# Staging of the transposed input at kernel start: the residual accumulator `acc` as landing buffer, a partition-major host layout of `xt`, and first loads spread over three DMA queues

A Trainium2 kernel in Tile, reviewed for correctness before it was run.

## The reference

~~~python
import math
import jax, jax.numpy as jnp
from jax import lax
import numpy as np
D_MODEL = 4096
BATCH = 1
SEQ = 256
DEPTH = 1
CHUNK = 64
W_A = 4096
H_A = 16
BW_A = W_A // H_A
CONV_W = 4
LRU_C = 8.0
W_B = 4096
G_B = 16
DG_B = W_B // G_B
SPATIAL = 128
MIX = W_A + W_B
IN_COLS = 2 * W_A + 3 * W_B
EPS = 1e-6
kernel_name = "hybrid_rglru_gmlp_parallel_heads"
def rmsnorm(x, g):
    xf = x.astype(jnp.float32)
    y = xf * lax.rsqrt(jnp.mean(xf * xf, axis=-1, keepdims=True) + EPS)
    return (y * g.astype(jnp.float32)).astype(x.dtype)
def layernorm_f32(x, g, b):
    xf = x.astype(jnp.float32)
    mu = jnp.mean(xf, axis=-1, keepdims=True)
    var = jnp.mean(jnp.square(xf - mu), axis=-1, keepdims=True)
    return (xf - mu) * lax.rsqrt(var + EPS) * g.astype(jnp.float32) + b.astype(jnp.float32)
def causal_depthwise_conv(x, w, b):
    S = x.shape[1]
    xp = jnp.pad(x, ((0, 0), (CONV_W - 1, 0), (0, 0)))
    y = b
    for k in range(CONV_W):
        y = y + xp[:, k:k + S, :] * w[k]
    return y
def rg_lru(x, w_a, b_a, w_x, b_x, lam):
    B, S, _ = x.shape
    xh = x.reshape(B, S, H_A, BW_A)
    r = jax.nn.sigmoid(jnp.einsum('bshi,hij->bshj', xh, w_a) + b_a).reshape(B, S, W_A)
    i = jax.nn.sigmoid(jnp.einsum('bshi,hij->bshj', xh, w_x) + b_x).reshape(B, S, W_A)
    log_a = -LRU_C * r.astype(jnp.float32) * jax.nn.softplus(-lam.astype(jnp.float32))
    a = jnp.exp(log_a)
    inp = jnp.sqrt(-jnp.expm1(2.0 * log_a)) * (i.astype(jnp.float32) * x.astype(jnp.float32))
    def combine(left, right):
        a_l, b_l = left
        a_r, b_r = right
        return a_l * a_r, a_r * b_l + b_r
    _, h = lax.associative_scan(combine, (a, inp), axis=1)
    return h.astype(x.dtype)
def spatial_gating(u, v, ln_g, ln_b, w_sp, b_sp):
    B, S, _ = v.shape
    n = S // SPATIAL
    vn = layernorm_f32(v, ln_g, ln_b).reshape(B, n, SPATIAL, G_B, DG_B)
    blk = jnp.arange(SPATIAL) // CHUNK
    mask = (blk[None, :] <= blk[:, None]).astype(jnp.float32)
    ws = w_sp.astype(jnp.float32) * mask
    s = jnp.einsum('gij,bnjgd->bnigd', ws, vn) + b_sp.astype(jnp.float32).T[None, None, :, :, None]
    return (u.astype(jnp.float32) * s.reshape(B, S, W_B)).astype(u.dtype)
def setup_inputs(seed: int = 0) -> dict:
    key = jax.random.key(seed)
    ks = jax.random.split(key, 16)
    f32 = jnp.float32
    x = jax.random.normal(ks[0], (BATCH, SEQ, D_MODEL), f32)
    norm_g = 1.0 + 0.1 * jax.random.normal(ks[1], (DEPTH, D_MODEL), f32)
    w_in = jax.random.normal(ks[2], (DEPTH, D_MODEL, IN_COLS), f32) * D_MODEL ** -0.5
    conv_w = jax.random.normal(ks[3], (DEPTH, CONV_W, W_A), f32) * CONV_W ** -0.5
    conv_b = 0.01 * jax.random.normal(ks[4], (DEPTH, W_A), f32)
    w_gate_a = jax.random.normal(ks[5], (DEPTH, H_A, BW_A, BW_A), f32) * BW_A ** -0.5
    b_gate_a = 0.01 * jax.random.normal(ks[6], (DEPTH, H_A, BW_A), f32)
    w_gate_x = jax.random.normal(ks[7], (DEPTH, H_A, BW_A, BW_A), f32) * BW_A ** -0.5
    b_gate_x = 0.01 * jax.random.normal(ks[8], (DEPTH, H_A, BW_A), f32)
    u0 = jax.random.uniform(ks[9], (DEPTH, W_A), f32, minval=0.9, maxval=0.999)
    a0 = u0 ** (1.0 / LRU_C)
    lru_lambda = jnp.log(a0) - jnp.log1p(-a0)
    ln_v_g = 1.0 + 0.1 * jax.random.normal(ks[10], (DEPTH, W_B), f32)
    ln_v_b = 0.01 * jax.random.normal(ks[11], (DEPTH, W_B), f32)
    w_spatial = 0.5 * jax.random.normal(ks[12], (DEPTH, G_B, SPATIAL, SPATIAL), f32) * SPATIAL ** -0.5
    b_spatial = 1.0 + 0.1 * jax.random.normal(ks[13], (DEPTH, G_B, SPATIAL), f32)
    w_out = jax.random.normal(ks[14], (DEPTH, MIX, D_MODEL), f32) * MIX ** -0.5
    final_g = 1.0 + 0.1 * jax.random.normal(ks[15], (D_MODEL,), f32)
    return {"x": x, "norm_g": norm_g, "w_in": w_in, "conv_w": conv_w, "conv_b": conv_b,
            "w_gate_a": w_gate_a, "b_gate_a": b_gate_a, "w_gate_x": w_gate_x, "b_gate_x": b_gate_x,
            "lru_lambda": lru_lambda, "ln_v_g": ln_v_g, "ln_v_b": ln_v_b,
            "w_spatial": w_spatial, "b_spatial": b_spatial, "w_out": w_out, "final_g": final_g}
def reference(x, norm_g, w_in, conv_w, conv_b, w_gate_a, b_gate_a, w_gate_x, b_gate_x,
              lru_lambda, ln_v_g, ln_v_b, w_spatial, b_spatial, w_out, final_g):
    for l in range(DEPTH):
        hn = rmsnorm(x, norm_g[l])
        proj = jnp.einsum('bsd,de->bse', hn, w_in[l])
        xa, ga, u, v, gb = jnp.split(proj, [W_A, 2 * W_A, 2 * W_A + W_B, 2 * W_A + 2 * W_B], axis=-1)
        xa = causal_depthwise_conv(xa, conv_w[l], conv_b[l])
        ya = rg_lru(xa, w_gate_a[l], b_gate_a[l], w_gate_x[l], b_gate_x[l], lru_lambda[l])
        yb = spatial_gating(jax.nn.gelu(u, approximate=False), jax.nn.gelu(v, approximate=False),
                            ln_v_g[l], ln_v_b[l], w_spatial[l], b_spatial[l])
        mixed = jnp.concatenate([ya * jax.nn.silu(ga), yb * jax.nn.silu(gb)], axis=-1)
        x = x + jnp.einsum('bse,ed->bsd', mixed, w_out[l])
    return rmsnorm(x, final_g)
_drawn_inputs = setup_inputs
def setup_inputs(seed=0):
    import zlib
    import numpy as np
    out = dict(_drawn_inputs(seed))
    spreads = {}
    factors = {'conv_b': 3.766, 'b_gate_a': 64.0, 'b_gate_x': 64.0, 'ln_v_g': 5.115, 'ln_v_b': 58.885}
    for name, (base, spread) in spreads.items():
        noise = np.random.default_rng([zlib.crc32(name.encode()), seed]).standard_normal(out[name].shape)
        drawn = base * np.exp(spread * noise) if base else spread * noise
        out[name] = __import__('jax').numpy.asarray(drawn.astype(out[name].dtype))
    for name, factor in factors.items():
        out[name] = (out[name] * factor).astype(out[name].dtype)
    return out
~~~

## The kernel before

This version passed the check below.

~~~python
from contextlib import ExitStack
import concourse.bass as bass
import concourse.tile as tile
from concourse import mybir
from concourse._compat import with_exitstack
F32 = mybir.dt.float32
F32R = mybir.dt.float32r
AF = mybir.ActivationFunctionType
ALU = mybir.AluOpType
PSUM = bass.MemoryType.PSUM
P = 128
NH = 16
D = 4096
S = 256
KT = D // P
EPS = 1e-6
X_A, G_A, U_T, V_T, G_T = 0, 8, 16, 24, 32
AHEAD = 3
N_G, C_W, C_B, B_A, B_X, LAM = 0, 1, 5, 6, 7, 8
@with_exitstack
def hybrid_trunk(ctx: ExitStack, tc: tile.TileContext, x, xt, par, w_t, w_g, ln_g, ln_b, ws_t, w_o, f_g, out):
    nc = tc.nc
    xt_v = xt.rearrange("(k p) t -> p k t", p=P)
    x_v = x.rearrange("(m p) d -> p m d", p=P)
    out_v = out.rearrange("(m p) d -> p m d", p=P)
    const = ctx.enter_context(tc.tile_pool(name="const", bufs=1))
    wraw = ctx.enter_context(tc.tile_pool(name="wraw", bufs=4))
    whi = ctx.enter_context(tc.tile_pool(name="whi", bufs=AHEAD + 1))
    wlo = ctx.enter_context(tc.tile_pool(name="wlo", bufs=AHEAD + 1))
    mixp = ctx.enter_context(tc.tile_pool(name="mixp", bufs=1))
    pj = ctx.enter_context(tc.tile_pool(name="pj", bufs=2, space=PSUM))
    po = ctx.enter_context(tc.tile_pool(name="po", bufs=4, space=PSUM))
    xctx = ExitStack()
    xpool = xctx.enter_context(tc.tile_pool(name="xpool", bufs=1, side="right"))
    xs = xpool.tile([P, KT, 2, S], F32R, name="xs")
    acc = const.tile([P, 2, D], F32, name="acc")
    prm = const.tile([P, 9 * KT + NH], F32, name="prm")
    rstd_tok = const.tile([P, 2], F32, name="rstd_tok")
    sp4 = const.tile([P, KT], F32, name="sp4")
    nc.scalar.dma_start(prm[:, 0:KT], par[:, 0:KT])
    nc.gpsimd.memset(sp4, 0.0)
    nc.scalar.copy(rstd_tok, sp4[:, 0:2])
    bsp = prm[:, 9 * KT : 9 * KT + NH]
    def prm_col(which, k):
        return prm[:, which * KT + k : which * KT + k + 1]
    def split(hi, lo, src, sub=nc.vector):
        nc.scalar.copy(hi, src)
        sub.tensor_tensor(lo, src, hi.bitcast(F32), op=ALU.subtract)
    gates_in = {X_A + 1: [(6, 0), (10, 1)]}
    for e in range(1, 8):
        gates_in[G_A + e] = [(10, 2 * e), (14, 2 * e + 1)]
    def plan_t(slab):
        keys = []
        for q in range(16):
            keys += [("t", slab, q)] + [("g", h, 0) for at, h in gates_in.get(slab, ()) if at == q]
        return keys
    def plan_o(e):
        return [("o", 2 * e + q, n) for n in range(8) for q in range(2)]
    plan = []
    for e in range(8):
        plan += plan_t(X_A + e) + plan_t(G_A + e) + (plan_o(e - 1) if e else [])
    for n in range(8):
        plan += plan_t(V_T + n) + (plan_o(7) if n == 0 else [])
    for e in range(8):
        plan += plan_t(U_T + e) + plan_t(G_T + e) + (plan_o(8 + e - 1) if e else [])
    plan += [("o", 30, n) for n in range(8)]
    sources = {"t": w_t, "g": w_g, "o": w_o}
    ready, todo = [], []
    issued, done, steps, credit = [0], [0], [0], [0.0]
    def load_split(key, hi_pool, lo_pool, hi_tag, sub=nc.vector):
        shape = [P, 4, S] if key[0] == "g" else [P, 2, 512]
        src = sources[key[0]]
        src = src[key[1]] if key[0] == "g" else src[key[1], key[2]]
        raw = wraw.tile(shape, F32, tag="raw", name="raw")
        hi = hi_pool.tile(shape, F32R, tag=hi_tag + "hi", name="hi")
        lo = lo_pool.tile(shape, F32R, tag=hi_tag + "lo", name="lo")
        nc.sync.dma_start(raw, src)
        split(hi, lo, raw, sub)
        return hi, lo
    def load_x(k, raw):
        nc.scalar.activation(xs[:, k, 0, :], raw, AF.Copy, scale=prm_col(N_G, k))
        nc.vector.scalar_tensor_tensor(
            xs[:, k, 1, :], raw, prm_col(N_G, k), xs[:, k, 0, :].bitcast(F32), op0=ALU.mult, op1=ALU.subtract
        )
    def first_chunk(q):
        raw = xraw.tile([P, 2, S], F32, tag="xraw", name="xraw")
        wr = wraw.tile([P, 2, 512], F32, tag="raw", name="raw")
        hi = whi.tile([P, 2, 512], F32R, tag="hi", name="hi")
        lo = wlo.tile([P, 2, 512], F32R, tag="lo", name="lo")
        for j in range(2):
            nc.sync.dma_start(raw[:, j, :], xt_v[:, 2 * q + j, :])
            nc.sync.dma_start(wr[:, j, :], w_t[X_A, q, :, j, :])
        for j in range(2):
            load_x(2 * q + j, raw[:, j, :])
            split(hi[:, j, :], lo[:, j, :], wr[:, j, :])
        return hi, lo
    def load_chunk(key):
        if key[:2] == ("t", X_A) and key[2] < 2:
            return first_chunk(key[2])
        if key[:2] == ("t", X_A):
            raw = xraw.tile([P, 2, S], F32, tag="xraw", name="xraw")
            nc.sync.dma_start(raw, xt_v[:, 2 * key[2] : 2 * key[2] + 2, :])
            if key[2] == 5:
                nc.sync.dma_start(prm[:, KT:], par[:, KT:])
            for j in range(2):
                load_x(2 * key[2] + j, raw[:, j, :])
        return load_split(key, whi, wlo, "")
    def take(*key):
        assert plan[issued[0] - len(ready)] == key, (plan[issued[0] - len(ready)], key)
        while issued[0] < len(plan) and len(ready) <= AHEAD:
            ready.append(load_chunk(plan[issued[0]]))
            issued[0] += 1
        return ready.pop(0)
    def work(n):
        credit[0] += n
        while credit[0] >= 1 and todo:
            todo.pop(0)()
            done[0] += 1
            credit[0] -= 1
        credit[0] %= 1
    def flush():
        work(len(todo))
    def mark():
        return done[0] + len(todo)
    def reach(m):
        work(max(0, m - done[0]))
    def rsqrt_mean(dst, ssum, pool, n, name):
        w = list(dst.shape)
        var = pool.tile(w, F32, tag="rs_var", name=f"rs_var_{name}")
        y = pool.tile(w, F32, tag="rs_y", name=f"rs_y_{name}")
        nc.vector.tensor_scalar(var, ssum, 1.0 / n, EPS, op0=ALU.mult, op1=ALU.add)
        rsqrt(dst, var, y)
    def rsqrt(dst, var, y):
        nc.scalar.activation(y, var, AF.Sqrt)
        nc.vector.reciprocal(dst, y)
        if var.shape[1] == 1:
            nc.vector.scalar_tensor_tensor(y, dst, var, dst, op0=ALU.mult, op1=ALU.mult)
        else:
            nc.vector.tensor_tensor(y, dst, dst, op=ALU.mult)
            nc.vector.tensor_tensor(y, y, var, op=ALU.mult)
        nc.vector.tensor_scalar(y, y, -0.5, 1.5, op0=ALU.mult, op1=ALU.add)
        nc.vector.tensor_tensor(dst, dst, y, op=ALU.mult)
    actx = ExitStack()
    mixa = actx.enter_context(tc.tile_pool(name="mixa", bufs=1))
    a1 = actx.enter_context(tc.tile_pool(name="a1", bufs=1))
    a2 = actx.enter_context(tc.tile_pool(name="a2", bufs=2))
    head = ExitStack()
    hp = head.enter_context(tc.tile_pool(name="hp", bufs=1))
    xraw = head.enter_context(tc.tile_pool(name="xraw", bufs=3))
    hp2 = head.enter_context(tc.tile_pool(name="hp2", bufs=2))
    ones = hp.tile([P, P], F32, name="ones")
    nc.gpsimd.memset(ones, 1.0)
    warm = po.tile([P, 512], F32, tag="po", name="warm")
    for _ in range(12):
        nc.tensor.matmul(warm[:, 0:P], lhsT=ones, rhs=ones, start=True, stop=True)
    xsq = hp.tile([P, 2, 8], F32, name="xsq")
    def queue_row_scale():
        def square(m, n):
            t = hp.tile([P, 512], F32, tag="junk", name="junk")
            nc.scalar.activation(t, acc[:, m, n * 512 : (n + 1) * 512], AF.Square, accum_out=xsq[:, m, n : n + 1])
        def scale():
            tot = hp.tile([P, 2], F32, name="tot")
            nc.vector.tensor_reduce(tot, xsq, axis=mybir.AxisListType.X, op=ALU.add)
            rsqrt_mean(rstd_tok, tot, hp2, D, "tok")
        for n in range(8):
            for m in range(2):
                todo.append(lambda m=m, n=n: square(m, n))
        todo.append(scale)
    def queue_softplus():
        lam = prm[:, LAM * KT : (LAM + 1) * KT]
        tiles = []
        def first():
            tile4 = hp.tile([P, 4, KT], F32, name="sp")
            tiles.extend(tile4[:, i, :] for i in range(4))
            s, z, z2, pl = tiles
            nc.scalar.activation(s, lam, AF.Abs)
            nc.scalar.activation(s, s, AF.Sigmoid, scale=-1.0)
            nc.vector.tensor_scalar(z, s, -1.0, 2.0, op0=ALU.mult, op1=ALU.add)
            nc.vector.reciprocal(z, z)
            nc.vector.tensor_tensor(z, z, s, op=ALU.mult)
            nc.vector.tensor_tensor(z2, z, z, op=ALU.mult)
            nc.vector.tensor_scalar(pl, z2, 1.0 / 17, 1.0 / 15, op0=ALU.mult, op1=ALU.add)
        def term(c):
            s, z, z2, pl = tiles
            nc.vector.tensor_tensor(pl, pl, z2, op=ALU.mult)
            nc.vector.tensor_scalar(pl, pl, 1.0 / c, None, op0=ALU.add)
        def final():
            s, z, z2, pl = tiles
            nc.vector.tensor_tensor(pl, pl, z, op=ALU.mult)
            nc.vector.tensor_scalar(z, lam, -1.0, 0.0, op0=ALU.mult, op1=ALU.max)
            nc.vector.scalar_tensor_tensor(pl, pl, 2.0, z, op0=ALU.mult, op1=ALU.add)
            nc.vector.tensor_scalar(sp4, pl, 4.0, None, op0=ALU.mult)
        todo.append(first)
        for c in (13, 11, 9, 7, 5, 3, 1):
            todo.append(lambda c=c: term(c))
        todo.append(final)
    def project_t(slab, items=1, hooks=()):
        ps = pj.tile([P, 2, 512], F32, tag="pj", name="ps")
        hooks = dict(zip([q for q, _ in gates_in.get(slab, ())], hooks))
        for q in range(KT // 2):
            hi, lo = take("t", slab, q)
            for j in range(2):
                k = 2 * q + j
                for m in range(2):
                    ms = slice(m * P, (m + 1) * P)
                    nc.tensor.matmul(ps[:, m, :], lhsT=xs[:, k, 0, ms], rhs=hi[:, j, :], start=k == 0, stop=False)
                    nc.tensor.matmul(ps[:, m, :], lhsT=xs[:, k, 0, ms], rhs=lo[:, j, :], start=False, stop=False)
                    nc.tensor.matmul(ps[:, m, :], lhsT=xs[:, k, 1, ms], rhs=hi[:, j, :], start=False, stop=k == KT - 1)
            i = steps[0] - 12
            steps[0] += 1
            if 0 <= i < 8:
                nc.sync.dma_start(acc[:, :, i * 512 : (i + 1) * 512], x_v[:, :, i * 512 : (i + 1) * 512])
            if i >= 4:
                work(items)
            if q in hooks:
                hooks[q]()
        return ps
    def queue_turned(dst, src, tr):
        tv = tr.rearrange("p (q c m t) -> p q c m t", q=4, c=4, m=2)
        def turn(m):
            sv = src[:, m, :].rearrange("p (c q r) -> p c q r", c=4, q=4)
            nc.vector.transpose(tv[:, :, :, m, :].rearrange("p q c t -> p c q t"), sv)
        def move(a):
            for q in range(4):
                part = tr[32 * a : 32 * a + 32, 256 * q : 256 * q + 256]
                nc.sync.dma_start(dst[32 * q : 32 * q + 32, 256 * a : 256 * a + 256], part)
        todo.append(lambda: turn(0))
        todo.append(lambda: turn(1))
        for a in range(4):
            todo.append(lambda a=a: move(a))
    def in_order(d, x0, n):
        return d.rearrange("p (a x t) -> p x a t", a=4, t=32)[:, x0 : x0 + n]
    def queue_silu(t, ps, pool, tag):
        def one(m):
            sg = pool.tile([P, 512], F32, tag=tag, name="sg")
            nc.scalar.activation(sg, ps[:, m, :], AF.Sigmoid, scale=rstd_tok[:, m : m + 1])
            nc.vector.scalar_tensor_tensor(t[:, m, :], ps[:, m, :], rstd_tok[:, m : m + 1], sg, op0=ALU.mult, op1=ALU.mult)
        todo.append(lambda: one(0))
        todo.append(lambda: one(1))
    def out_step(ps, mix, k, chunk, j, m, start, stop):
        hi, lo = chunk
        ms = slice(m * P, (m + 1) * P)
        nc.tensor.matmul(ps, lhsT=mix[:, k, 0, ms], rhs=hi[:, j, :], start=start, stop=False)
        nc.tensor.matmul(ps, lhsT=mix[:, k, 0, ms], rhs=lo[:, j, :], start=False, stop=False)
        nc.tensor.matmul(ps, lhsT=mix[:, k, 1, ms], rhs=hi[:, j, :], start=False, stop=stop)
    def add_out(ps, m, n):
        ns = slice(n * 512, (n + 1) * 512)
        nc.vector.tensor_tensor(acc[:, m, ns], ps, acc[:, m, ns], op=ALU.add)
    def out_project(e, mix, extra=None, items=1):
        for n in range(8):
            ps = [po.tile([P, 512], F32, tag="po", name="po_t") for _ in range(2)]
            for q in range(2):
                chunk = take("o", 2 * e + q, n)
                for m in range(2):
                    for j in range(2):
                        out_step(ps[m], mix, 2 * q + j, chunk, j, m, q + j == 0, q + j == 2)
                work(items)
            for m in range(2):
                add_out(ps[m], m, n)
            if extra is not None:
                extra(n)
    def queue_x(h, xc):
        y = a2.tile([P, 2, S], F32, name="y")
        def conv(c):
            k, xk = 2 * h + c, xc[:, c, :]
            nc.vector.tensor_scalar(y[:, c, :], xk, prm_col(C_W + 3, k), prm_col(C_B, k), op0=ALU.mult, op1=ALU.add)
            for back in range(1, 4):
                nc.vector.scalar_tensor_tensor(
                    y[:, c, back:], xk[:, : S - back], prm_col(C_W + 3 - back, k), y[:, c, back:], op0=ALU.mult, op1=ALU.add
                )
        todo.append(lambda: conv(0))
        todo.append(lambda: conv(1))
        return y
    def queue_split(y):
        yh = a1.tile([P, 2, S], F32R, name="yh")
        yl = a1.tile([P, 2, S], F32R, name="yl")
        todo.append(lambda: split(yh, yl, y))
        return yh, yl, mark()
    def queue_front(e, ps):
        t = a1.tile([P, 2, 512], F32, tag="t", name="t")
        xc = a1.tile([P, 4, S], F32, tag="c", name="xc")
        def evict(m):
            nc.scalar.activation(t[:, m, :], ps[:, m, :], AF.Copy, scale=rstd_tok[:, m : m + 1])
        todo.append(lambda: evict(0))
        todo.append(lambda: evict(1))
        tr = a1.tile([P, 1024], F32, name="tr")
        flat = t.rearrange("p m x -> p (m x)")
        queue_turned(flat, t, tr)
        def settle(i):
            own = xc[:, 2 * i : 2 * i + 2, :].rearrange("p c (m a t) -> p (c m) a t", m=2, a=4)
            nc.scalar.copy(own, in_order(flat, 4 * i, 4))
        todo.append(lambda: None)
        todo.append(lambda: settle(0))
        y = queue_x(2 * e, xc[:, 0:2, :])
        halves.append(queue_split(y))
        todo.append(lambda: settle(1))
        return [y, queue_x(2 * e + 1, xc[:, 2:4, :])]
    def queue_side(ps):
        t = a1.tile([P, 2, 512], F32, tag="t", name="t")
        g = a1.tile([P, 4, S], F32, tag="c", name="ga").rearrange("p c s -> p (c s)")
        queue_silu(t, ps, a1, "rec")
        queue_turned(g, t, a1.tile([P, 1024], F32, name="tr"))
        return g
    def gate_products(h, yh, yl):
        gh, gl = take("g", h, 0)
        both = []
        for w in range(2):
            ps = po.tile([P, 2, S], F32, tag="po", name="pgate")
            for c in range(2):
                cs = slice(c * P, (c + 1) * P)
                for k in range(2):
                    nc.tensor.matmul(ps[:, c, :], lhsT=gh[:, 2 * w + k, cs], rhs=yh[:, k, :], start=k == 0, stop=False)
                    nc.tensor.matmul(ps[:, c, :], lhsT=gh[:, 2 * w + k, cs], rhs=yl[:, k, :], start=False, stop=False)
                    nc.tensor.matmul(ps[:, c, :], lhsT=gl[:, 2 * w + k, cs], rhs=yh[:, k, :], start=False, stop=k == 1)
            both.append(ps)
        return both
    def queue_gates(h, both, y):
        r, gi = (a2.tile([P, 2, S], F32, name=f"gate_{nm}") for nm in "ri")
        sq2 = a2.tile([P, 2, S], F32, name="sq2")
        def sigmoid(o, ps, bias):
            for c in range(2):
                nc.scalar.activation(o[:, c, :], ps[:, c, :], AF.Sigmoid, bias=prm_col(bias, 2 * h + c))
        def decay():
            for c in range(2):
                nc.scalar.activation(r[:, c, :], r[:, c, :], AF.Tanh, scale=sp4[:, 2 * h + c : 2 * h + c + 1])
            nc.scalar.activation(sq2, r, AF.Sqrt, scale=4.0)
            nc.scalar.activation(r, r, AF.Copy, bias=1.0)
            nc.gpsimd.tensor_tensor(gi, gi, y, op=ALU.mult)
        todo.append(lambda: sigmoid(r, both[0], B_A))
        todo.append(lambda: sigmoid(gi, both[1], B_X))
        todo.append(decay)
        return r, gi, sq2
    def queue_scans(scans, g, mix):
        def invert(i, c):
            r = scans[i][0]
            nc.vector.reciprocal(r[:, c, :], r[:, c, :])
        def drive(i):
            r, gi, sq2 = scans[i]
            nc.gpsimd.tensor_tensor(gi, gi, r, op=ALU.mult)
        def decay(i):
            r, gi, sq2 = scans[i]
            nc.gpsimd.tensor_tensor(gi, gi, sq2, op=ALU.mult)
            nc.vector.tensor_scalar(r, r, 2.0, -1.0, op0=ALU.mult, op1=ALU.add)
        def scan(i, c):
            r, gi, sq2 = scans[i]
            nc.vector.tensor_tensor_scan(sq2[:, c, :], r[:, c, :], gi[:, c, :], 0.0, op0=ALU.mult, op1=ALU.add)
        def gated(i):
            h = scans[i][2].rearrange("p c (m a t) -> p (c m) a t", m=2, a=4)
            nc.gpsimd.tensor_tensor(h, in_order(g, 4 * i, 4), h, op=ALU.mult)
        def halve(i):
            split(mix[:, 2 * i : 2 * i + 2, 0, :], mix[:, 2 * i : 2 * i + 2, 1, :], scans[i][2])
        for f in (
            lambda: invert(0, 0), lambda: invert(0, 1), lambda: drive(0), lambda: invert(1, 0), lambda: invert(1, 1),
            lambda: decay(0), lambda: drive(1), lambda: scan(0, 0), lambda: decay(1), lambda: scan(0, 1),
            lambda: scan(1, 0), lambda: scan(1, 1), lambda: gated(0), lambda: gated(1), lambda: None,
            lambda: halve(0), lambda: halve(1),
        ):
            todo.append(f)
    def gate_hooks(e, ys, scans):
        def one(i):
            yh, yl, there = halves.pop()
            reach(there)
            both = gate_products(2 * e + i, yh, yl)
            if i == 0:
                halves.append(queue_split(ys[1]))
            scans.append(queue_gates(2 * e + i, both, ys[i]))
            if (e, i) == (0, 1):
                queue_scans(scans, pending[2], pending[1])
        return [lambda: one(0), lambda: one(1)]
    def new_mix(e):
        return (mixp if e % 2 else mixa).tile([P, 4, 2, S], F32R, tag="mix", name="mix")
    halves = []
    pending, hooks = None, ()
    for e in range(8):
        ps = project_t(X_A + e, 2 if e == 1 else 1, hooks)
        if e == 0:
            queue_row_scale()
        if e == 1:
            head.close()
        ys = queue_front(e, ps)
        if e == 0:
            queue_softplus()
        scans = []
        hooks = gate_hooks(e, ys, scans)
        ps = project_t(G_A + e, 2 if e < 2 else 1.5, hooks if e else ())
        mix = new_mix(e)
        g = queue_side(ps)
        if e:
            queue_scans(scans, g, mix)
            out_project(*pending[:2])
        pending = (e, mix, g)
    ps = project_t(V_T)
    flush()
    actx.close()
    b1 = ctx.enter_context(tc.tile_pool(name="b1", bufs=1))
    bctx = ExitStack()
    bconst = bctx.enter_context(tc.tile_pool(name="bconst", bufs=1))
    v = bconst.tile([P, 2, D], F32, name="v")
    stats = bconst.tile([P, 2, 8, 6], F32, name="stats")
    mv = bconst.tile([P, 2, 2], F32, name="mv")
    rv = bconst.tile([P, 2], F32, name="rv")
    def queue_v(n, ps):
        def one(m):
            ns = slice(n * 512, (n + 1) * 512)
            nc.scalar.activation(v[:, m, ns], ps[:, m, :], AF.Gelu, scale=rstd_tok[:, m : m + 1])
            nc.vector.bn_stats(stats[:, m, n, :], v[:, m, ns])
        todo.append(lambda: one(0))
        todo.append(lambda: one(1))
    def v_stats():
        for m in range(2):
            nc.vector.bn_aggr(mv[:, m, :], stats[:, m, :, :])
        rsqrt_mean(rv, mv[:, :, 1], bconst, 1.0, "ln")
    queue_v(0, ps)
    out_project(*pending[:2])
    for n in range(1, 8):
        queue_v(n, project_t(V_T + n))
    todo.append(v_stats)
    flush()
    def load_spatial(e):
        raw = b1.tile([P, 2, P], F32, name="ws")
        hi = b1.tile([P, 2, P], F32R, name="ws_hi")
        lo = b1.tile([P, 2, P], F32R, name="ws_lo")
        nc.sync.dma_start(raw, ws_t[2 * e : 2 * e + 2].rearrange("g j i -> j g i"))
        nc.gpsimd.memset(raw[64:128, :, 0:64], 0.0)
        split(hi, lo, raw)
        return hi, lo
    def queue_normalise(h):
        cs = slice(h * S, (h + 1) * S)
        vh = b1.tile([P, 2, S], F32R, name="vh")
        vl = b1.tile([P, 2, S], F32R, name="vl")
        def one():
            affine = b1.tile([P, 2, S], F32, tag="tmp", name="affine")
            gain, shift = affine[:, 0, :], affine[:, 1, :]
            nc.sync.dma_start(gain, ln_g[:, cs].partition_broadcast(P))
            nc.sync.dma_start(shift, ln_b[:, cs].partition_broadcast(P))
            for m in range(2):
                nc.vector.tensor_scalar(
                    v[:, m, cs], v[:, m, cs], mv[:, m, 0:1], rv[:, m : m + 1], op0=ALU.subtract, op1=ALU.mult
                )
                nc.gpsimd.tensor_tensor(v[:, m, cs], v[:, m, cs], gain, op=ALU.mult)
                nc.gpsimd.tensor_tensor(v[:, m, cs], v[:, m, cs], shift, op=ALU.add)
        todo.append(one)
        todo.append(lambda: split(vh, vl, v[:, :, cs]))
        return vh, vl
    def queue_u(u, ps):
        def one(m):
            nc.scalar.activation(u[:, m, :], ps[:, m, :], AF.Gelu, scale=rstd_tok[:, m : m + 1])
        todo.append(lambda: one(0))
        todo.append(lambda: one(1))
    def mix_tokens(i, ws, vn):
        (wh, wl), (vh, vl) = ws, vn
        pm = po.tile([P, 2, S], F32, tag="po", name="pm")
        nc.tensor.matmul(pm, lhsT=wh[:, i, :], rhs=vh, start=True, stop=False)
        nc.tensor.matmul(pm, lhsT=wh[:, i, :], rhs=vl, start=False, stop=False)
        nc.tensor.matmul(pm, lhsT=wl[:, i, :], rhs=vh, start=False, stop=True)
        return pm
    def queue_gating(h, pm, u):
        def one(m):
            us = u[:, m, (h % 2) * S : (h % 2 + 1) * S]
            nc.vector.scalar_tensor_tensor(us, pm[:, m, :], bsp[:, h : h + 1], us, op0=ALU.add, op1=ALU.mult)
        todo.append(lambda: one(0))
        todo.append(lambda: one(1))
    def queue_mix(u, gb, mix):
        flat = u.rearrange("p m x -> p (m x)")
        queue_turned(flat, u, gb.rearrange("p m x -> p (m x)"))
        def halve(c):
            hi, lo = (mix[:, c, h, :].rearrange("p (m a t) -> p m a t", m=2, a=4) for h in range(2))
            split(hi, lo, in_order(flat, 2 * c, 2))
        todo.append(lambda: None)
        for c in range(4):
            todo.append(lambda c=c: halve(c))
    res = []
    def resident(n):
        res.append(load_split(("o", 31, n), resp, resp, f"r{n}"))
    pending = None
    vn = queue_normalise(0)
    flush()
    for e in range(8):
        ws = load_spatial(e)
        ps = project_t(U_T + e)
        flush()
        u = b1.tile([P, 2, 512], F32, name="u")
        queue_u(u, ps)
        flush()
        pms = [mix_tokens(0, ws, vn)]
        queue_gating(2 * e, pms[0], u)
        vn = queue_normalise(2 * e + 1)
        gb = b1.tile([P, 2, 512], F32, name="gb")
        queue_silu(gb, project_t(G_T + e), b1, "tmp")
        pms.append(mix_tokens(1, ws, vn))
        queue_gating(2 * e + 1, pms[1], u)
        todo.append(lambda u=u, gb=gb: nc.gpsimd.tensor_tensor(u, u, gb, op=ALU.mult))
        if e < 7:
            vn = queue_normalise(2 * e + 2)
            if pending is not None:
                out_project(*pending, items=2)
            mix = mixp.tile([P, 4, 2, S], F32R, tag="mix", name="mix")
            queue_mix(u, gb, mix)
            pending = (8 + e, mix)
    xctx.close()
    bctx.close()
    resp = ctx.enter_context(tc.tile_pool(name="resp", bufs=1, side="right"))
    fin = ctx.enter_context(tc.tile_pool(name="fin", bufs=1))
    fin2 = ctx.enter_context(tc.tile_pool(name="fin2", bufs=2))
    fg = fin.tile([P, D], F32, name="fg")
    ssq = fin.tile([P, 2, 9], F32, name="ssq")
    mix = fin.tile([P, 4, 2, S], F32R, name="mix")
    queue_mix(u, gb, mix)
    out_project(*pending, extra=lambda n: resident(n - 3) if n >= 3 else None)
    flush()
    for n in range(8):
        ps = [po.tile([P, 512], F32, tag="po", name="po_t") for _ in range(2)]
        chunk = take("o", 30, n)
        for m in range(2):
            for j in range(2):
                out_step(ps[m], mix, j, chunk, j, m, j == 0, j == 1)
        for m in range(2):
            add_out(ps[m], m, n)
        if n in (0, 2, 4):
            resident(5 + n // 2)
        if n % 2:
            ns = slice((n // 2) * 1024, (n // 2 + 1) * 1024)
            nc.sync.dma_start(fg[:, ns], f_g[:, ns].partition_broadcast(P))
    part = fin.tile([P, 1], F32, name="part")
    nc.scalar.activation(part, rstd_tok[:, 0:1], AF.Sqrt)
    for m in range(2):
        for n in range(8):
            ns = slice(n * 512, (n + 1) * 512)
            parts = 2 if (m, n) == (1, 7) else 1
            for h in range(parts):
                w = 512 // parts
                hs = slice(n * 512 + h * w, n * 512 + (h + 1) * w)
                ps = po.tile([P, 512], F32, tag="po", name="po_t")
                for j in range(2):
                    hi, lo = (t[:, :, h * w : (h + 1) * w] for t in res[n])
                    out_step(ps[:, :w], mix, 2 + j, (hi, lo), j, m, j == 0, j == 1)
                nc.vector.tensor_tensor(acc[:, m, hs], ps[:, :w], acc[:, m, hs], op=ALU.add)
                nc.scalar.activation(ps[:, :w], acc[:, m, hs], AF.Square, scale=D**-0.5, accum_out=ssq[:, m, n + h : n + h + 1])
            if m == 0 or n < 3:
                nc.gpsimd.tensor_tensor(acc[:, m, ns], acc[:, m, ns], fg[:, ns], op=ALU.mult)
            if (m, n) == (1, 6):
                nc.vector.tensor_reduce(part, ssq[:, 1, 0:7], axis=mybir.AxisListType.X, op=ALU.add)
                nc.vector.tensor_scalar(part, part, EPS, None, op0=ALU.add)
            work(1)
        var = fin2.tile([P, 1], F32, name="var")
        y = fin2.tile([P, 1], F32, name="y")
        rs = fin2.tile([P, 1], F32, name="rs")
        if m == 0:
            nc.vector.tensor_reduce(var, ssq[:, 0, 0:8], axis=mybir.AxisListType.X, op=ALU.add)
            nc.vector.tensor_scalar(var, var, EPS, None, op0=ALU.add)
        else:
            nc.vector.scalar_tensor_tensor(var, ssq[:, 1, 7:8], part, ssq[:, 1, 8:9], op0=ALU.add, op1=ALU.add)
        rsqrt(rs, var, y)
        def finish(m, n, rs):
            ns = slice(n * 512, (n + 1) * 512)
            if m and n >= 3:
                nc.vector.scalar_tensor_tensor(acc[:, m, ns], acc[:, m, ns], rs, fg[:, ns], op0=ALU.mult, op1=ALU.mult)
            elif m == 0 and n >= 5:
                nc.vector.tensor_scalar(acc[:, m, ns], acc[:, m, ns], rs, None, op0=ALU.mult)
            else:
                nc.scalar.mul(acc[:, m, ns], acc[:, m, ns], rs)
            nc.sync.dma_start(out_v[:, m, ns], acc[:, m, ns])
        for n in (0, 3, 4, 1, 5, 6, 2, 7) if m else range(8):
            todo.append(lambda m=m, n=n, rs=rs: finish(m, n, rs))
    flush()
def kernel(x, norm_g, w_in, conv_w, conv_b, w_gate_a, b_gate_a, w_gate_x, b_gate_x, lru_lambda, ln_v_g, ln_v_b,
           w_spatial, b_spatial, w_out, final_g):
    import numpy as np
    import concourse.bacc as bacc
    from concourse.bass_utils import run_bass_kernel_spmd
    def arr(a):
        return np.ascontiguousarray(a)
    x2 = np.asarray(x).reshape(S, D)
    rows = [np.asarray(norm_g).reshape(1, D), np.asarray(conv_w).reshape(4, D), np.asarray(conv_b).reshape(1, D),
            np.asarray(b_gate_a).reshape(1, D), np.asarray(b_gate_x).reshape(1, D), np.asarray(lru_lambda).reshape(1, D)]
    par = np.concatenate(rows, 0).reshape(9, KT, P).transpose(2, 0, 1).reshape(P, 9 * KT)
    par = np.concatenate([par, np.asarray(b_spatial)[0].T], 1)
    w = np.asarray(w_in)[0]
    slabs = w.reshape(16, 2, P, 40, 512).transpose(3, 0, 2, 1, 4)
    gates = np.stack([np.asarray(w_gate_a)[0], np.asarray(w_gate_x)[0]], 1).reshape(16, 2, 2, P, S)
    ins = {
        "x": arr(x2),
        "xt": arr(x2.T),
        "par": arr(par),
        "w_t": arr(slabs),
        "w_g": arr(gates.transpose(0, 3, 1, 2, 4).reshape(16, P, 4, S)),
        "ln_g": arr(ln_v_g),
        "ln_b": arr(ln_v_b),
        "ws_t": arr(np.asarray(w_spatial)[0].transpose(0, 2, 1)),
        "w_out": arr(np.asarray(w_out)[0].reshape(32, 2, P, 8, 512).transpose(0, 3, 2, 1, 4)),
        "f_g": arr(np.asarray(final_g).reshape(1, D)),
    }
    nc = bacc.Bacc("TRN2", target_bir_lowering=False, num_devices=1)
    args = [nc.dram_tensor(f"in_{n}", a.shape, mybir.dt.from_np(a.dtype), kind="ExternalInput").ap() for n, a in ins.items()]
    args.append(nc.dram_tensor("out_0", (S, D), F32, kind="ExternalOutput").ap())
    with tile.TileContext(nc) as tc:
        hybrid_trunk(tc, *args)
    r = run_bass_kernel_spmd(nc, [{f"in_{n}": a for n, a in ins.items()}], core_ids=[0])
    return np.asarray(r.results[0]["out_0"]).reshape(1, S, D)
~~~

## The change

The separate three-slot pool for raw transposed input is dropped. The raw chunks now land in `acc`, which is idle until the residual `x` is loaded into it and whose 2 x 4096 floats per partition hold exactly the 32 x 256 floats of `xt`. The host lays `xt` out as partition, k, token, so that a multi-k chunk is one contiguous run per partition. The first six k tiles are issued from the ScalarE and GpSimd queues ahead of everything else, which leaves the sync queue free for the first weight chunks.

~~~diff
--- before.py
+++ after.py
@@ -19,9 +19,8 @@
 N_G, C_W, C_B, B_A, B_X, LAM = 0, 1, 5, 6, 7, 8
 @with_exitstack
 def hybrid_trunk(ctx: ExitStack, tc: tile.TileContext, x, xt, par, w_t, w_g, ln_g, ln_b, ws_t, w_o, f_g, out):
     nc = tc.nc
-    xt_v = xt.rearrange("(k p) t -> p k t", p=P)
     x_v = x.rearrange("(m p) d -> p m d", p=P)
     out_v = out.rearrange("(m p) d -> p m d", p=P)
     const = ctx.enter_context(tc.tile_pool(name="const", bufs=1))
     wraw = ctx.enter_context(tc.tile_pool(name="wraw", bufs=4))
@@ -36,9 +35,12 @@
     acc = const.tile([P, 2, D], F32, name="acc")
     prm = const.tile([P, 9 * KT + NH], F32, name="prm")
     rstd_tok = const.tile([P, 2], F32, name="rstd_tok")
     sp4 = const.tile([P, KT], F32, name="sp4")
+    nc.scalar.dma_start(acc[:, 0, 0:256], xt[:, 0, :])
     nc.scalar.dma_start(prm[:, 0:KT], par[:, 0:KT])
+    for ks in (slice(1, 2), slice(2, 4), slice(4, 6)):
+        nc.gpsimd.dma_start(acc[:, 0, ks.start * S : ks.stop * S], xt[:, ks, :])
     nc.gpsimd.memset(sp4, 0.0)
     nc.scalar.copy(rstd_tok, sp4[:, 0:2])
     bsp = prm[:, 9 * KT : 9 * KT + NH]
     def prm_col(which, k):
@@ -81,26 +83,27 @@
         nc.scalar.activation(xs[:, k, 0, :], raw, AF.Copy, scale=prm_col(N_G, k))
         nc.vector.scalar_tensor_tensor(
             xs[:, k, 1, :], raw, prm_col(N_G, k), xs[:, k, 0, :].bitcast(F32), op0=ALU.mult, op1=ALU.subtract
         )
+    def x_raw(q):
+        return acc[:, q // 8, (q % 8) * 512 : (q % 8 + 1) * 512].rearrange("p (j t) -> p j t", j=2)
     def first_chunk(q):
-        raw = xraw.tile([P, 2, S], F32, tag="xraw", name="xraw")
         wr = wraw.tile([P, 2, 512], F32, tag="raw", name="raw")
         hi = whi.tile([P, 2, 512], F32R, tag="hi", name="hi")
         lo = wlo.tile([P, 2, 512], F32R, tag="lo", name="lo")
         for j in range(2):
-            nc.sync.dma_start(raw[:, j, :], xt_v[:, 2 * q + j, :])
             nc.sync.dma_start(wr[:, j, :], w_t[X_A, q, :, j, :])
         for j in range(2):
-            load_x(2 * q + j, raw[:, j, :])
+            load_x(2 * q + j, x_raw(q)[:, j, :])
             split(hi[:, j, :], lo[:, j, :], wr[:, j, :])
         return hi, lo
     def load_chunk(key):
         if key[:2] == ("t", X_A) and key[2] < 2:
             return first_chunk(key[2])
         if key[:2] == ("t", X_A):
-            raw = xraw.tile([P, 2, S], F32, tag="xraw", name="xraw")
-            nc.sync.dma_start(raw, xt_v[:, 2 * key[2] : 2 * key[2] + 2, :])
+            raw = x_raw(key[2])
+            if key[2] > 2:
+                nc.sync.dma_start(raw, xt[:, 2 * key[2] : 2 * key[2] + 2, :])
             if key[2] == 5:
                 nc.sync.dma_start(prm[:, KT:], par[:, KT:])
             for j in range(2):
                 load_x(2 * key[2] + j, raw[:, j, :])
@@ -145,9 +148,8 @@
     a1 = actx.enter_context(tc.tile_pool(name="a1", bufs=1))
     a2 = actx.enter_context(tc.tile_pool(name="a2", bufs=2))
     head = ExitStack()
     hp = head.enter_context(tc.tile_pool(name="hp", bufs=1))
-    xraw = head.enter_context(tc.tile_pool(name="xraw", bufs=3))
     hp2 = head.enter_context(tc.tile_pool(name="hp2", bufs=2))
     ones = hp.tile([P, P], F32, name="ones")
     nc.gpsimd.memset(ones, 1.0)
     warm = po.tile([P, 512], F32, tag="po", name="warm")
@@ -579,9 +581,9 @@
     slabs = w.reshape(16, 2, P, 40, 512).transpose(3, 0, 2, 1, 4)
     gates = np.stack([np.asarray(w_gate_a)[0], np.asarray(w_gate_x)[0]], 1).reshape(16, 2, 2, P, S)
     ins = {
         "x": arr(x2),
-        "xt": arr(x2.T),
+        "xt": arr(x2.T.reshape(KT, P, S).transpose(1, 0, 2)),
         "par": arr(par),
         "w_t": arr(slabs),
         "w_g": arr(gates.transpose(0, 3, 1, 2, 4).reshape(16, P, 4, S)),
         "ln_g": arr(ln_v_g),
~~~

## The check

The check is the build for the chip, then a run in the instruction-level simulator with its race detector on. The run must end, and the outputs must be finite and agree with the reference within bounds. The ways it can end:

A. it passes
B. a data race: two accesses to the same memory (SBUF, PSUM or DRAM) that nothing orders, a PSUM bank conflict among them
C. a semaphore race: a wait that different increments can meet, or an increment or clear that is not ordered with a wait and can change what the wait sees
D. deadlock or hang: instructions wait on each other for ever, whether the build finds the cycle, the simulator stops, or the run times out
E. NaN or inf turns up in an output or on the way
F. wrong values: finite, but they differ from the reference by more than the check allows
G. a read of memory that was never written or still holds another tile's data, or an access out of bounds
H. the build refuses the kernel: no space, an operand or instruction that the hardware rules do not allow, or a check of the builder such as low-precision accumulation
I. the chip stops the program with an error

## The review, before the run

**Layout.** The host builds `x2.T.reshape(KT, P, S).transpose(1, 0, 2)`, so `xt[p, k, t]` is row `k*128+p` of `x2.T`. That is what the removed `"(k p) t -> p k t"` view gave. Safe.

**Placement.** `x_raw(q)` is `acc[:, q // 8, (q % 8) * 512 : ...]`, which is flat position `q*512`, or k = 2q at `2q*256`. The sixteen chunks cover 8192 floats, exactly `[2, 4096]`, and do not overlap one another.

**Coverage before the reads.**
- The scalar DMA writes k = 0 to columns 0:256.
- The gpsimd DMAs write k = 1 to 256:512, k = 2..3 to 512:1024 and k = 4..5 to 1024:1536. Together these cover q = 0, 1 and 2.
- `if key[2] > 2` loads q = 3..15 from sync. No chunk is missed, so no NaN is read.
- `prm[:, 0:KT]` is still loaded before the first `load_x`, and the remaining `prm` columns are still loaded at `key[2] == 5`.

**Reuse of `acc` for the residual (the riskiest place).** `acc[:, :, i*512:(i+1)*512]` is overwritten at step `12 + i`, which destroys `x_raw(i)` and `x_raw(8 + i)`.
- `take` fills `ready` to `AHEAD + 1 = 4` entries before popping. At q = 12, chunks 12..15 have therefore been issued.
- Slab 0 has no entries in `gates_in`, so its first sixteen plan entries are exactly its sixteen t chunks.
- Every `load_x` up to q = 15 thus precedes the i = 0 overwrite in program order. The last overwrite, i = 7, comes at step 19.
- With `AHEAD` at 3 the margin is exact: chunk 15 is issued in the same step, but before the `acc` load. Chunk 15 itself is only overwritten at i = 7.
- ScalarE and VectorE both read the raw chunk. Both are earlier accessors of the same tile, so the framework makes the residual DMA wait for both reads and for the earlier DMA write.

**Residual reads.** `square(m, n)` must see `x`, not leftover `xt`. The work queue starts at i = 4 (step 16) with `items` = 2. Step 16 + n therefore runs both squares for n, when residual chunks up to n + 4 (at most 7) are already issued. Later `add_out` calls come well after.

**Deadlock.** The residual DMA on sync waits for ScalarE and VectorE work that depends only on DMAs earlier in program order. The `wraw`, `whi` and `wlo` slot counts and order are unchanged. Removing `xraw` removes slot waits and adds none.

**Space and names.** Three slots of 2 KiB per partition are freed in `head`. No reference to `xraw` or `xt_v` remains. `hp` and `hp2` close as before.

**Engines.** The gpsimd transfers are plain fp32 copies with no cast or transpose. The DMA page of the Trainium skill allows these on any of the three queues. The new DMAs write disjoint parts of `acc`. No PSUM access changes.

**Operand shapes.** This deserves the least trust. `acc[:, 0, ks.start * S : ks.stop * S]` is `[128, n*256]`, while `xt[:, ks, :]` is `[128, n, 256]`. Element counts and order agree (256, 512 and 512 per partition), and the source run is contiguous. A strict equal-shape check in the DMA builder would refuse this. The earlier version already fed `fg[:, ns]` from `f_g[:, ns].partition_broadcast(P)` with a `[1, 1024]` source, which hints that rank need not match but does not prove it. The remaining `xt` loads use matching shapes.

**Numerics.** The same values reach the same instructions, including the hi/lo split. Only the source address changes.

Chances: A 0.80, B 0.03, C 0.01, D 0.03, E 0.01, F 0.02, G 0.01, H 0.08, I 0.01.

Forecast: A

## The result

The version passed the check. It also gave the right result on a Trainium2 chip.

## Which parts matter

Each of these was run through the same check:

- the change without its part at lines 40 to 41 (from `nc.scalar.dma_start(prm[:, 0:KT], par[:, 0:KT])`) of the kernel before: read memory that it had not written, or went out of bounds ("RuntimeError: Attempt to read data for sbuf tensor acc_80 (id: 7) accessed memory that's uninitialized")
- the change without its part at lines 149 to 583 (from `xraw = head.enter_context(tc.tile_pool(name="xraw", bufs=3))`) of the kernel before: was refused by the build ("IndexError: too many indices for AP: access pattern is 2-dimensional, but 3 were indexed /   line 600, in kernel: hybrid_trunk(tc, *args) /   line 39, in hybrid_trunk: nc.scalar.dma_start(acc[:, 0, 0:256], xt[:, 0, :])")

## Why

The change makes `acc` serve twice. It first holds the raw transposed input and later the residual `x`. It needs every raw chunk to be written before it is read, every reader to finish before the residual overwrites that chunk, the residual to be in place before its own readers, and the host array to match the new indexing.

**Coverage.** `x_raw(q)` is flat position `q*512` in `[2, 4096]`, so q = 0..15 tile `acc` without overlap. The ScalarE-queue load writes k = 0. The loop over `slice(1, 2), slice(2, 4), slice(4, 6)` writes k = 1..5, ending at column 1536, which is the end of q = 2. `if key[2] > 2` then loads q = 3..15.

The run without the part at lines 40 to 41, where the early loads were added, stopped with "Attempt to read data for sbuf tensor acc_80 (id: 7) accessed memory that's uninitialized". Nothing else fills those columns before `load_x` reads them. The message does not say which chunk was read first. A guard of `> 3` would leave q = 3 unwritten and should fail the same way; not run.

**Host layout.** `xt` is now indexed as `[p, k, t]` directly, with the `xt_v` view gone. The `reshape(KT, P, S).transpose(1, 0, 2)` supplies exactly that order. The run that left out the part holding it was refused at `nc.scalar.dma_start(acc[:, 0, 0:256], xt[:, 0, :])`, because a 2-dimensional pattern was given three indices. That run also kept the old `xraw` pool line, but the error names the indexing.

**Reuse of `acc`.** `take` keeps filling while `len(ready) <= AHEAD`, so during trip q of the first slab chunks up to q + 3 have been issued. The residual load for i runs at step 12 + i and overwrites raw chunks i and 8 + i. Chunk 8 + i was issued at trip 5 + i, so its load and its `load_x` reads stand seven trips earlier in the code. The framework then orders the overwrite after those accesses, and the race detector found nothing.

Had `steps[0] - 12` been `steps[0] - 4`, chunk 8 would be issued at trip 5, after residual i = 0 at trip 4. The raw input would land on top of `x`, giving finite but wrong values; not run.

**Residual readers.** `queue_row_scale` is called after the first slab. Its squares start at step 16 with two items per step, so the squares for n run at step 16 + n. Residual n was issued at step 12 + n.

**Waits.** The residual load, later in code order, waits for the raw load and the `load_x` reads, which stand earlier. Those depend on nothing later, so no cycle arises there. Removing `xraw` takes away its slot waits.

**Operand rank.** The gpsimd loads pair a 2-dimensional destination with `xt[:, ks, :]`, which has three dimensions. Element counts agree at 256, 512 and 512 per partition, and the pass shows that the builder accepts these loads.

The evidence does not settle how much slack the reuse really has, since no run moved the residual load. It also says nothing about speed.

## On a chip

The DMA page of the Trainium skill says that transfers from the three issuing queues share the same 16 engines and that only the full semaphore count shows that data has landed. Here the version also gave the right result on a Trainium2 chip, which is one more observation rather than a test of every possible timing.

## The review in hindsight

The forecast was right. Three checks decided it: the coverage count of k = 0..5 against `key[2] > 2`, the host-layout equivalence, and the observation that every raw chunk's reads precede the residual load in program order. The two runs with a part left out show that the early loads and the 3-dimensional host array are needed; the pass itself bears out the full coverage and the order of the host data.

One statement can mislead: "With `AHEAD` at 3 the margin is exact". It is right for the condition the review set, that every `load_x` precede residual i = 0, but that condition is stricter than needed: it compares the issue of chunk 15 with residual i = 0, which does not overwrite chunk 15. Compared region by region, chunk 8 + i is issued at trip 5 + i and overwritten at step 12 + i, a slack of seven trips. Even an `AHEAD` of 0 would leave four by the same count. The next sentence of the review, that chunk 15 is only overwritten at i = 7, already shows this, so the conclusion stands.

Ranking the operand rank of the early loads as the least trusted place was reasonable, because no earlier line settled it. The build accepted it.

## What to carry to other kernels

When a buffer is lent to other data before its main use, list which ranges are written by which load and confirm that no range is left out; here, leaving out the early loads ended in a read of uninitialized memory. Count the trip at which each region gets its last early write and read, and the trip of its first later write, region by region rather than for the buffer as a whole. When a view is removed on the device side, check that the host array carries the new shape, since the old 2-dimensional array was refused at the first three-index access.
